# Re-ordered SBUF layout: small tensors, matmul operands and the per-iteration parameter tile placed at new addresses

A Trainium2 kernel in raw Bass, reviewed for correctness before it was run.

## The reference

~~~python
import jax, jax.numpy as jnp
from jax import lax
import numpy as np
D_MODEL = 1024
BATCH = 1
SEQ = 512
DEPTH = 1
N_MEM = 256
POOL_WIDTH = D_MODEL
POOL_WINDOWS = (2, 4, 8, 16)
POOL_GROUPS = len(POOL_WINDOWS)
POOL_GROUP_DIM = POOL_WIDTH // POOL_GROUPS
LRU_WIDTH = D_MODEL
LRU_HEADS = 8
LRU_HEAD_DIM = LRU_WIDTH // LRU_HEADS
LRU_CONV = 4
LRU_C = 8.0
SCONV_WIDTH = D_MODEL
SCONV_K = 3
N_BRANCH = 3
SPLIT_POINTS = (POOL_WIDTH,
                POOL_WIDTH + LRU_WIDTH,
                POOL_WIDTH + LRU_WIDTH + SCONV_WIDTH,
                POOL_WIDTH + LRU_WIDTH + 2 * SCONV_WIDTH,
                POOL_WIDTH + LRU_WIDTH + 3 * SCONV_WIDTH)
IN_COLS = POOL_WIDTH + LRU_WIDTH + 3 * SCONV_WIDTH + N_BRANCH * D_MODEL
X_HEADS = 4
X_HEAD_DIM = D_MODEL // X_HEADS
D_FF = -(-8 * D_MODEL // (3 * 256)) * 256
ALPHA = (2 * DEPTH) ** 0.25
BETA = (8 * DEPTH) ** -0.25
LN_EPS = 1e-5
kernel_name = "hybrid_pool_rglru_shortconv_deepnorm"
def layer_norm(x, g, b):
    xf = x.astype(jnp.float32)
    mu = jnp.mean(xf, axis=-1, keepdims=True)
    var = jnp.mean(jnp.square(xf - mu), axis=-1, keepdims=True)
    y = (xf - mu) * lax.rsqrt(var + LN_EPS)
    return (y * g.astype(jnp.float32) + b.astype(jnp.float32)).astype(x.dtype)
def causal_depthwise_conv(u, w):
    k, c = w.shape
    return lax.conv_general_dilated(
        u, w[:, None, :].astype(u.dtype), window_strides=(1,),
        padding=((k - 1, 0),), dimension_numbers=("NWC", "WIO", "NWC"),
        feature_group_count=c)
def multiscale_pool(u, pool_w, pool_scale):
    bsz, s, _ = u.shape
    uf = u.astype(jnp.float32)
    cs = jnp.cumsum(uf, axis=1)
    count = jnp.arange(1, s + 1, dtype=jnp.float32)[None, :, None]
    outs = []
    for g, win in enumerate(POOL_WINDOWS):
        sl = slice(g * POOL_GROUP_DIM, (g + 1) * POOL_GROUP_DIM)
        c = cs[..., sl]
        lag = jnp.pad(c, ((0, 0), (win, 0), (0, 0)))[:, :s]
        outs.append((c - lag) / jnp.minimum(count, float(win)) - uf[..., sl])
    p = jnp.stack(outs, axis=2).astype(u.dtype)
    y = jnp.einsum("bsgc,gcd->bsgd", p, pool_w).reshape(bsz, s, POOL_WIDTH)
    return y * pool_scale
def rg_lru(u, conv_w, conv_b, w_r, b_r, w_i, b_i, lam):
    v = causal_depthwise_conv(u, conv_w) + conv_b
    bsz, s, _ = v.shape
    vh = v.reshape(bsz, s, LRU_HEADS, LRU_HEAD_DIM)
    r = jax.nn.sigmoid(jnp.einsum("bshc,hcd->bshd", vh, w_r).reshape(bsz, s, LRU_WIDTH) + b_r)
    i = jax.nn.sigmoid(jnp.einsum("bshc,hcd->bshd", vh, w_i).reshape(bsz, s, LRU_WIDTH) + b_i)
    log_a = -LRU_C * r.astype(jnp.float32) * jax.nn.softplus(-lam.astype(jnp.float32))
    a = jnp.exp(log_a)
    bterm = jnp.sqrt(-jnp.expm1(2.0 * log_a)) * (i * v).astype(jnp.float32)
    def combine(left, right):
        a1, b1 = left
        a2, b2 = right
        return a1 * a2, a2 * b1 + b2
    _, h = lax.associative_scan(combine, (a, bterm), axis=1)
    return h.astype(u.dtype)
def gated_short_conv(b_gate, c_gate, h, conv_w, w_out):
    return (b_gate * causal_depthwise_conv(c_gate * h, conv_w)) @ w_out
def hybrid_mixer(x, w_in, b_in, pool_w, pool_scale, lru_conv_w, lru_conv_b,
                 lru_w_r, lru_b_r, lru_w_i, lru_b_i, lru_lambda, lru_w_out,
                 sconv_w, sconv_w_out, w_mix_out):
    bsz, s, _ = x.shape
    z = x @ w_in + b_in
    z_pool, z_lru, z_b, z_c, z_h, z_gate = jnp.split(z, SPLIT_POINTS, axis=-1)
    y_pool = multiscale_pool(z_pool, pool_w, pool_scale)
    y_lru = rg_lru(z_lru, lru_conv_w, lru_conv_b, lru_w_r, lru_b_r,
                   lru_w_i, lru_b_i, lru_lambda) @ lru_w_out
    y_conv = gated_short_conv(z_b, z_c, z_h, sconv_w, sconv_w_out)
    gates = jax.nn.sigmoid(z_gate).reshape(bsz, s, N_BRANCH, D_MODEL)
    merged = (gates[:, :, 0] * y_pool + gates[:, :, 1] * y_lru
              + gates[:, :, 2] * y_conv)
    return merged @ w_mix_out
def memory_cross_attention(x, mem, w_q, w_k, w_v, w_o):
    bsz, s, _ = x.shape
    m = mem.shape[1]
    q = (x @ w_q).reshape(bsz, s, X_HEADS, X_HEAD_DIM)
    k = (mem @ w_k).reshape(bsz, m, X_HEADS, X_HEAD_DIM)
    v = (mem @ w_v).reshape(bsz, m, X_HEADS, X_HEAD_DIM)
    scores = jnp.einsum("bshd,bmhd->bhsm", q, k).astype(jnp.float32) * (X_HEAD_DIM ** -0.5)
    p = jax.nn.softmax(scores, axis=-1).astype(x.dtype)
    o = jnp.einsum("bhsm,bmhd->bshd", p, v).reshape(bsz, s, D_MODEL)
    return o @ w_o
def swiglu(x, w_gate, w_up, w_down):
    return (jax.nn.silu(x @ w_gate) * (x @ w_up)) @ w_down
def setup_inputs(seed: int = 0) -> dict:
    key = jax.random.key(seed)
    ks = jax.random.split(key, 28)
    def nrm(k, shape, scale):
        return jax.random.normal(k, shape, jnp.float32) * scale
    a0 = jax.random.uniform(ks[12], (DEPTH, LRU_WIDTH), jnp.float32, 0.9, 0.999)
    sig = a0 ** (1.0 / LRU_C)
    lru_lambda = jnp.log(sig) - jnp.log1p(-sig)
    return {
        "x": nrm(ks[0], (BATCH, SEQ, D_MODEL), 1.0),
        "mem": nrm(ks[1], (BATCH, N_MEM, D_MODEL), 1.0),
        "w_in": nrm(ks[2], (DEPTH, D_MODEL, IN_COLS), D_MODEL ** -0.5),
        "b_in": nrm(ks[3], (DEPTH, IN_COLS), 0.02),
        "pool_w": nrm(ks[4], (DEPTH, POOL_GROUPS, POOL_GROUP_DIM, POOL_GROUP_DIM), POOL_GROUP_DIM ** -0.5),
        "pool_scale": 1.0 + nrm(ks[5], (DEPTH, POOL_WIDTH), 0.1),
        "lru_conv_w": nrm(ks[6], (DEPTH, LRU_CONV, LRU_WIDTH), LRU_CONV ** -0.5),
        "lru_conv_b": nrm(ks[7], (DEPTH, LRU_WIDTH), 0.02),
        "lru_w_r": nrm(ks[8], (DEPTH, LRU_HEADS, LRU_HEAD_DIM, LRU_HEAD_DIM), LRU_HEAD_DIM ** -0.5),
        "lru_b_r": nrm(ks[9], (DEPTH, LRU_WIDTH), 0.02),
        "lru_w_i": nrm(ks[10], (DEPTH, LRU_HEADS, LRU_HEAD_DIM, LRU_HEAD_DIM), LRU_HEAD_DIM ** -0.5),
        "lru_b_i": nrm(ks[11], (DEPTH, LRU_WIDTH), 0.02),
        "lru_lambda": lru_lambda,
        "lru_w_out": nrm(ks[13], (DEPTH, LRU_WIDTH, D_MODEL), LRU_WIDTH ** -0.5),
        "sconv_w": nrm(ks[14], (DEPTH, SCONV_K, SCONV_WIDTH), SCONV_K ** -0.5),
        "sconv_w_out": nrm(ks[15], (DEPTH, SCONV_WIDTH, D_MODEL), SCONV_WIDTH ** -0.5),
        "w_mix_out": nrm(ks[16], (DEPTH, D_MODEL, D_MODEL), BETA * D_MODEL ** -0.5),
        "xa_w_q": nrm(ks[17], (DEPTH, D_MODEL, D_MODEL), D_MODEL ** -0.5),
        "xa_w_k": nrm(ks[18], (DEPTH, D_MODEL, D_MODEL), D_MODEL ** -0.5),
        "xa_w_v": nrm(ks[19], (DEPTH, D_MODEL, D_MODEL), BETA * D_MODEL ** -0.5),
        "xa_w_o": nrm(ks[20], (DEPTH, D_MODEL, D_MODEL), BETA * D_MODEL ** -0.5),
        "ffn_w_gate": nrm(ks[21], (DEPTH, D_MODEL, D_FF), D_MODEL ** -0.5),
        "ffn_w_up": nrm(ks[22], (DEPTH, D_MODEL, D_FF), D_MODEL ** -0.5),
        "ffn_w_down": nrm(ks[23], (DEPTH, D_FF, D_MODEL), BETA * D_FF ** -0.5),
        "ln_g": 1.0 + nrm(ks[24], (DEPTH, 3, D_MODEL), 0.05),
        "ln_b": nrm(ks[25], (DEPTH, 3, D_MODEL), 0.02),
    }
def reference(x, mem, w_in, b_in, pool_w, pool_scale, lru_conv_w, lru_conv_b,
              lru_w_r, lru_b_r, lru_w_i, lru_b_i, lru_lambda, lru_w_out,
              sconv_w, sconv_w_out, w_mix_out, xa_w_q, xa_w_k, xa_w_v, xa_w_o,
              ffn_w_gate, ffn_w_up, ffn_w_down, ln_g, ln_b):
    for l in range(DEPTH):
        mix = hybrid_mixer(x, w_in[l], b_in[l], pool_w[l], pool_scale[l],
                           lru_conv_w[l], lru_conv_b[l], lru_w_r[l], lru_b_r[l],
                           lru_w_i[l], lru_b_i[l], lru_lambda[l], lru_w_out[l],
                           sconv_w[l], sconv_w_out[l], w_mix_out[l])
        x = layer_norm(ALPHA * x + mix, ln_g[l, 0], ln_b[l, 0])
        xa = memory_cross_attention(x, mem, xa_w_q[l], xa_w_k[l], xa_w_v[l], xa_w_o[l])
        x = layer_norm(ALPHA * x + xa, ln_g[l, 1], ln_b[l, 1])
        ff = swiglu(x, ffn_w_gate[l], ffn_w_up[l], ffn_w_down[l])
        x = layer_norm(ALPHA * x + ff, ln_g[l, 2], ln_b[l, 2])
    return x
_drawn_inputs = setup_inputs
def setup_inputs(seed=0):
    import zlib
    import numpy as np
    out = dict(_drawn_inputs(seed))
    spreads = {}
    factors = {'lru_b_r': 64.0, 'lru_b_i': 50.336}
    for name, (base, spread) in spreads.items():
        noise = np.random.default_rng([zlib.crc32(name.encode()), seed]).standard_normal(out[name].shape)
        drawn = base * np.exp(spread * noise) if base else spread * noise
        out[name] = __import__('jax').numpy.asarray(drawn.astype(out[name].dtype))
    for name, factor in factors.items():
        out[name] = (out[name] * factor).astype(out[name].dtype)
    return out
~~~

## The kernel before

This version passed the check below.

Parts that the change does not touch are left out, as marked.

~~~python
from contextlib import ExitStack
import concourse.bass as bass
from concourse import mybir
ALU = mybir.AluOpType
ACT = mybir.ActivationFunctionType
AX = mybir.AxisListType
F32 = mybir.dt.float32
F32R = mybir.dt.float32r
P = 128
SPLIT_SLOTS = 4
RAW_SLOTS = 2
LOOKAHEAD = SPLIT_SLOTS - 1
LN_EPS = 1e-5
POOL_WINDOWS = (2, 4, 8, 16)
POOL_PAD = max(POOL_WINDOWS)
LRU_TAPS = 4
SCONV_TAPS = 3
TINY = 2.0 ** -100
(B_POOL, B_LRU, B_B, B_C, B_H, B_GATE0, B_GATE1, B_GATE2, POOL_SCALE, LRU_W0, LRU_W1, LRU_W2, LRU_W3,
 LRU_B, RATE_R_B, RATE_I_B, LAMBDA, SC_W0, SC_W1, SC_W2, DECAY, DECAY_EXP) = range(22)
class Signal:
    def __init__(self, sem, credit=0):
        self.sem, self.credit = sem, credit
    def done(self, n):
        return n + (1 + self.credit)
def hybrid_layer(nc, x, mem, w_in, b_in, pool_w, pool_scale, lru_conv_w, lru_conv_b, lru_w_r, lru_b_r,
                 lru_w_i, lru_b_i, lru_lambda, lru_w_out, sconv_w, sconv_w_out, w_mix_out, xa_w_q,
                 xa_w_k, xa_w_v, xa_w_o, ffn_w_gate, ffn_w_up, ffn_w_down, ln_g, ln_b, out):
    _, SEQ, D = x.shape
    M = mem.shape[1]
    FF = ffn_w_gate.shape[2]
    DEPTH = w_in.shape[0]
    ALPHA = (2 * DEPTH) ** 0.25
    KT = D // P
    TT = SEQ // P
    MT = M // P
    HT = FF // P
    HEADS = 4
    HD = D // HEADS
    SCORE_SCALE = float(HD) ** -0.5
    GROUPS = len(POOL_WINDOWS)
    COLS = 2048 // KT
    HALF = D // 2
    assert DEPTH == 1 and SEQ == 512 and COLS == 256 and HD == 256 and D == 1024
    A_BODY, B_BODY, F_BODY, G_BODY = 12, 20, 4, 4
    A_ITERS, B_ITERS, F_ITERS = GROUPS, KT // 4, HT // 2
    HEAD_STEPS = 6
    A0 = 0
    B0 = A0 + A_BODY * A_ITERS
    C0 = B0 + B_BODY * B_ITERS
    D0 = C0 + KT
    E0 = D0 + HEAD_STEPS * HEADS
    F0 = E0 + KT
    G0 = F0 + F_BODY * F_ITERS
    G_ITERS = (HT - 6) // G_BODY
    G_TAIL = HT - G_ITERS * G_BODY
    STEPS = G0 + HT
    POOL_STEPS = (0, 1, 2, 3)
    S_UNIT = 3
    with ExitStack() as ctx:
        def sb(name, shape, dt=F32, where=ctx):
            return where.enter_context(nc.sbuf_tensor(name, shape, dt))
        def signal(name, credit=0):
            return Signal(ctx.enter_context(nc.semaphore(name)), credit)
        ident = sb("ident", [P, P])
        par = sb("par", [P, DECAY_EXP + 1, KT])
        corr = sb("corr", [P, GROUPS, POOL_PAD])
        inv_win = sb("inv_win", [P, GROUPS])
        xT_h = sb("xT_h", [P, KT, SEQ], F32R)
        xT_l = sb("xT_l", [P, KT, SEQ], F32R)
        raw = sb("raw", [P, RAW_SLOTS, 2048])
        wh = sb("wh", [P, SPLIT_SLOTS, 1024], F32R)
        wl = sb("wl", [P, SPLIT_SLOTS, 1024], F32R)
        act32 = sb("act32", [P, KT, SEQ])
        cur = sb("cur", [P, DECAY_EXP + 1, 2])
        cur_b = sb("cur_b", [P, 3, 4])
        soft = sb("soft", [P, 8, KT])
        sums = sb("sums", [P, TT, 2])
        neg_mean = sb("neg_mean", [P, TT])
        squares = sb("squares", [P, TT])
        dev = sb("dev", [P, TT])
        eps = sb("eps", [P, 1])
        rstd = sb("rstd", [P, TT])
        row_max = sb("row_max", [P, TT])
        neg_max = sb("neg_max", [P, TT])
        row_sum = sb("row_sum", [P, TT])
        inv_sum = sb("inv_sum", [P, TT])
        with ExitStack() as scope:
            lru_h = sb("lru_h", [P, KT, SEQ], F32R, scope)
            lru_l = sb("lru_l", [P, KT, SEQ], F32R, scope)
            cnv_h = sb("cnv_h", [P, KT, SEQ], F32R, scope)
            cnv_l = sb("cnv_l", [P, KT, SEQ], F32R, scope)
        with ExitStack() as scope:
            sb("lru_first", [P, KT - 2, SEQ], F32, scope)
            u1 = sb("u1", [P, POOL_PAD + SEQ], F32, scope)
            sb("to_cnv_h", [P, (2 * KT + KT - 2) * SEQ - (KT - 2) * SEQ - (POOL_PAD + SEQ)], F32, scope)
            ra1 = sb("ra1", [P, 2, SEQ], F32, scope)
            sb("cnv_first", [P, KT - 2, SEQ], F32, scope)
            si1 = sb("si1", [P, 2, SEQ], F32, scope)
        st_h = sb("st_h", [P, SPLIT_SLOTS, SEQ], F32R)
        st_l = sb("st_l", [P, SPLIT_SLOTS, SEQ], F32R)
        gb = sb("gb", [P, 2, D])
        xnat = sb("xnat", [P, TT, D])
        kT_h = sb("kT_h", [P, 2, M], F32R)
        kT_l = sb("kT_l", [P, 2, M], F32R)
        v_h = sb("v_h", [P, 2, MT, HD], F32R)
        v_l = sb("v_l", [P, 2, MT, HD], F32R)
        qT_h = sb("qT_h", [P, 2, SEQ], F32R)
        qT_l = sb("qT_l", [P, 2, SEQ], F32R)
        probs = sb("probs", [P, TT, M])
        silu = probs[:].rearrange("p t m -> p (t m)").rearrange("p (l s) -> p l s", l=2)
        scaled = probs[:].rearrange("p t m -> p (t m)")
        with ExitStack() as scope:
            u = (sb("u", [P, POOL_PAD + SEQ], F32, scope)[:], u1[:])
            ws = (sb("ws", [P, SEQ], F32, scope)[:], act32[:, KT - 1, :])
            p_h = sb("p_h", [P, 2, SEQ], F32R, scope)
            p_l = sb("p_l", [P, 2, SEQ], F32R, scope)
            zl = sb("zl", [P, LRU_TAPS - 1 + SEQ], F32, scope)
            v = sb("v", [P, 2, SEQ], F32, scope)
            vr_h = sb("vr_h", [P, 2, SEQ], F32R, scope)
            vr_l = sb("vr_l", [P, 2, SEQ], F32R, scope)
            c = sb("c", [P, 2, SEQ], F32, scope)
            ch = sb("ch", [P, SCONV_TAPS - 1 + SEQ], F32, scope)
            o = sb("o", [P, 2, SEQ], F32, scope)
            rt = (sb("rt", [P, SEQ], F32, scope)[:], ra1[:, 0, :])
            ae = (sb("ae", [P, SEQ], F32, scope)[:], ra1[:, 1, :])
            sq = (sb("sq", [P, SEQ], F32, scope)[:], si1[:, 0, :])
            ig = (sb("ig", [P, SEQ], F32, scope)[:], si1[:, 1, :])
        with ExitStack() as scope:
            gates = sb("gates", [P, 3, 2, SEQ], F32, scope)
            memT_h = sb("memT_h", [P, KT, M], F32R, scope)
            memT_l = sb("memT_l", [P, KT, M], F32R, scope)
            mem_nat = sb("mem_nat", [P, MT, D], F32, scope)
            pT_h = sb("pT_h", [P, MT, SEQ], F32R, scope)
            pT_l = sb("pT_l", [P, MT, SEQ], F32R, scope)
        with ExitStack() as scope:
            rows = sb("rows", [P, 2, P], F32, scope)
            tok1 = sb("tok1", [P, POOL_PAD], F32, scope)
        hidden = sb("hidden", [P, HT, SEQ])
        ps = ctx.enter_context(nc.psum_tensor("ps", [P, 8, 512], F32))
        x_in = [ctx.enter_context(nc.semaphore(f"x_in{t}")) for t in range(TT)]
        rows_in = ctx.enter_context(nc.semaphore("rows_in"))
        rows_in_act = ctx.enter_context(nc.semaphore("rows_in_act"))
        first_in = ctx.enter_context(nc.semaphore("first_in"))
        raw_in = [ctx.enter_context(nc.semaphore(f"raw_in{n}")) for n in range(RAW_SLOTS)]
        small_in = ctx.enter_context(nc.semaphore("small_in"))
        mem_in = ctx.enter_context(nc.semaphore("mem_in"))
        res_in = ctx.enter_context(nc.semaphore("res_in"))
        gb_in = ctx.enter_context(nc.semaphore("gb_in"))
        stored = ctx.enter_context(nc.semaphore("stored"))
        consts = signal("consts")
        ident_set = signal("ident_set")
        iv_done = signal("iv_done", 2)
        weights_used = signal("weights_used", SPLIT_SLOTS)
        par_full = signal("par_full")
        xt_full = signal("xt_full")
        tok_full = signal("tok_full")
        scores_full = signal("scores_full")
        q_first = signal("q_first")
        pT_full = signal("pT_full")
        pv_full = signal("pv_full")
        w_hi = signal("w_hi")
        xt_hi = signal("xt_hi")
        soft_exp = signal("soft_exp")
        zl_full = signal("zl_full")
        v_tap0 = signal("v_tap0")
        vr_hi = signal("vr_hi")
        u_full = signal("u_full")
        p_hi = signal("p_hi", 2)
        c_full = signal("c_full")
        r_full = signal("r_full")
        i_full = signal("i_full", 2)
        t_full = signal("t_full")
        e_full = signal("e_full")
        sq_full = signal("sq_full")
        o_tap0 = signal("o_tap0")
        gate_full = signal("gate_full", 3)
        st_hi = signal("st_hi")
        squares_done = signal("squares_done")
        dev_full = signal("dev_full")
        kT_hi = signal("kT_hi")
        v_hi = signal("v_hi")
        q_hi = signal("q_hi")
        exp_done = signal("exp_done")
        pT_hi = signal("pT_hi")
        silu_full = signal("silu_full", 1)
        w_lo = signal("w_lo", SPLIT_SLOTS)
        xt_lo = signal("xt_lo")
        par_done = signal("par_done")
# ... lines 190 to 214 left out
        CONV, POOL, LRU, SCONV, OUT, LN = 3, 3, 8, 3, 3, 4
# ... lines 216 to 221 left out
        LOADS = {"A": (0, 0, 3, 2), "B": (12, 8, 5, 5), "C": (22, 18, 0, 0), "D": (24, 20, 0, 0),
                 "E": (30, 26, 0, 0), "F": (32, 28, 1, 1), "G": (43, 39, 1, 1)}
        FIRST = {"A": A0, "B": B0, "C": C0, "D": D0, "E": E0, "F": F0, "G": G0}
        BODY = {"A": A_BODY, "B": B_BODY, "C": 0, "D": 0, "E": 0, "F": F_BODY, "G": G_BODY}
# ... lines 226 to 236 left out
        def raw_part(phase, s):
            r, half = s // 2 % RAW_SLOTS, s % 2
            size = 512 if is_small(phase, s) else 1024
            return raw[:, r, half * size:(half + 1) * size], size
        def param_rows():
            def tiles(w):
# ... lines 243 to 253 left out
        def _(sp):
# ... lines 255 to 258 left out
            def slot(unit):
                return raw[:, unit % RAW_SLOTS, :]
            def col_slot(unit):
                return slot(unit).rearrange("p (k n) -> p k n", k=KT)
            def row_slot(unit):
                return slot(unit).rearrange("p (k n) -> p k n", k=2)
            for t in range(TT):
                sp.dma_start(act32[:].rearrange("p k s -> p (k s)")[:, t * D:(t + 1) * D],
                             x[0, t * P:(t + 1) * P, :]).then_inc(x_in[t], 16)
                if t == 1:
# ... lines 269 to 321 left out
        def _(pool):
# ... lines 323 to 330 left out
            def split(n):
                pool.wait_ge(w_hi.sem, w_hi.done(n))
                pool.wait_ge(w_lo.sem, w_lo.done(n - 1))
                src = raw[:, n // 2 % RAW_SLOTS, n % 2 * 1024:(n % 2 + 1) * 1024]
                nc.gpsimd.tensor_tensor(wl[:, n % SPLIT_SLOTS, :], src, wh[:, n % SPLIT_SLOTS, :].bitcast(F32),
                                        ALU.subtract).then_inc(w_lo.sem, 1)
            split(A0)
# ... lines 338 to 362 left out
        def _(pe):
# ... lines 364 to 369 left out
            def col_unit(phase, it, unit, bank, mh, ml, width=SEQ, first=None):
                for half in range(2):
                    s = 2 * unit + half
                    weights_ready(phase, it, s)
                    h_, l_ = (w[:, s % SPLIT_SLOTS, :].rearrange("p (k n) -> p k n", k=4) for w in (wh, wl))
                    for l in range(2):
                        for k in range(4):
# ... lines 377 to 391 left out
            pe.wait_ge(consts.sem, consts.done(0))
            x_nat0 = act32[:].rearrange("p k s -> p (k s)").rearrange("p (t d) -> p t d", t=TT)
            def keep_busy(n):
                for _ in range(n):
# ... lines 396 to 403 left out
            def half_tokens(phase, unit, bank, part, between):
                tokens = slice(part * SEQ // 2, (part + 1) * SEQ // 2)
                for half in range(2):
                    s = 2 * unit + half
                    if part == 0:
                        weights_ready(phase, 0, s)
                    h_, l_ = (w[:, s, :].rearrange("p (k n) -> p k n", k=4) for w in (wh, wl))
                    for l in range(2):
                        for k in range(4):
                            kk = 4 * half + k
                            last = mm3(ps[:, bank + l, tokens],
                                       h_[:, k, l * P:(l + 1) * P], l_[:, k, l * P:(l + 1) * P],
                                       xT_h[:, kk, tokens], xT_l[:, kk, tokens], kk == 0, kk == KT - 1)
                    if part == 1:
                        last.then_inc(weights_used.sem, 1)
                    if (part, s) in between:
                        between[(part, s)]()
            def a_pass(i, first=False):
# ... lines 422 to 432 left out
                else:
                    pe.wait_ge(i_full.sem, i_full.done(i * 2 - 2))
                    col_unit("A", i, 0, 0, xT_h, xT_l)
                pe.wait_ge(i_full.sem, i_full.done(i * 2 - 1))
                col_unit("A", i, 1, 2, xT_h, xT_l)
                pe.wait_ge(sconv_step.sem, sconv_step.done(i * (2 * SCONV) - SCONV))
                col_unit("A", i, 2, 4, xT_h, xT_l)
                weights_ready("A", i, 6)
                pe.wait_ge(p_lo.sem, p_lo.done(j1))
                pe.wait_ge(par_done.sem, par_done.done(0))
                pe.wait_ge(out_step.sem, out_step.done(i * (2 * OUT) - OUT))
                h_, l_ = (w[:, 2, 0:512].rearrange("p (k n) -> p k n", k=2) for w in (wh, wl))
                for l in range(2):
                    for k in range(2):
                        last = mm3(ps[:, 6 + l, :], h_[:, k, l * P:(l + 1) * P], l_[:, k, l * P:(l + 1) * P],
                                   p_h[:, k, :], p_l[:, k, :], k == 0, k == 1)
                last.then_inc(weights_used.sem, 1)
                weights_ready("A", i, 7)
                pe.wait_ge(vr_lo.sem, vr_lo.done(j1))
                pe.wait_ge(u_full.sem, u_full.done(j1))
                for l in range(2):
                    for g in range(2):
                        at = (2 * g + l) * P
                        last = mm3(ps[:, 2 * l + g, :], wh[:, 3, at:at + P], wl[:, 3, at:at + P],
                                   vr_h[:, l, :], vr_l[:, l, :], True, True)
                last.then_inc(weights_used.sem, 1)
                pe.wait_ge(c_full.sem, c_full.done(j1))
                col_unit("A", i, 4, 4, xT_h, xT_l)
                pe.wait_ge(ypool.sem, ypool.done(j1))
                col_unit("A", i, 5, 6, xT_h, xT_l)
            a_pass(0, first=True)
            with pe.Fori(1, A_ITERS) as i:
                a_pass(i)
            with pe.Fori(0, B_ITERS) as i:
                pe.wait_ge(i_full.sem, i_full.done(KT - 2))
                pe.wait_ge(merge_step.sem, merge_step.done(i * 20 + (merge_at(-1, 1, 1))))
                col_unit("B", i, 0, 0, xT_h, xT_l)
                pe.wait_ge(i_full.sem, i_full.done(KT - 1))
                pe.wait_ge(merge_step.sem, merge_step.done(i * 20 + (merge_at(-1, 3, 1))))
                col_unit("B", i, 1, 2, xT_h, xT_l)
                pe.wait_ge(sconv_step.sem, sconv_step.done(SCONV * (KT - 1)))
                pe.wait_ge(gate_full.sem, gate_full.done(i * 12 - 3))
                col_unit("B", i, 2, 4, xT_h, xT_l)
                pe.wait_ge(out_step.sem, out_step.done(OUT * KT - 1))
                pe.wait_ge(gate_full.sem, gate_full.done(i * 12 - 1))
# ... lines 478 to 481 left out
                pe.wait_ge(gate_full.sem, gate_full.done(i * 12 + 3))
                col_unit("B", i, 5, 2, xT_h, xT_l)
                pe.wait_ge(gate_full.sem, gate_full.done(i * 12 + 5))
                col_unit("B", i, 6, 4, xT_h, xT_l)
                pe.wait_ge(merge_step.sem, merge_step.done(i * 20 + merge_at(0, 1, 1)))
                col_unit("B", i, 7, 6, xT_h, xT_l)
                pe.wait_ge(merge_step.sem, merge_step.done(i * 20 + merge_at(0, 3, 1)))
                col_unit("B", i, 8, 0, lru_h, lru_l)
# ... lines 490 to 495 left out
            def accumulate_half(slot, bank, t, half, start, stop):
                return mm3(ps[:, bank + half, :],
                           st_h[:, slot, t * P:(t + 1) * P], st_l[:, slot, t * P:(t + 1) * P],
                           wh[:, slot, half * HALF:(half + 1) * HALF], wl[:, slot, half * HALF:(half + 1) * HALF],
                           start, stop)
            def accumulate(slot, bank, t, start, stop):
# ... lines 502 to 507 left out
            def k_outer(phase, it, s, stage, start):
                k_ready(phase, it, s, stage)
                for t in range(TT):
                    last = accumulate(s % SPLIT_SLOTS, 2 * t, t, start, False)
                last.then_inc(weights_used.sem, 1)
            def turn_next(phase, t):
# ... lines 514 to 517 left out
            def last_four(phase, s0, stage0, t, bank):
                if phase == "G" and t == TT - 1:
                    for half in range(2):
                        for n in range(4):
                            last = accumulate_half((s0 + n) % SPLIT_SLOTS, bank, t, half, False, n == 3)
                        if half == 0:
                            last.then_inc(tok_full.sem, 1)
                    last.then_inc(weights_used.sem, 1)
                    return
                for n in range(4):
                    if n == 2 and t >= 2 and phase != "G":
                        turn_next(phase, t - 2)
                    if t == 0:
                        k_ready(phase, 0, s0 + n, stage0 + n)
                    last = accumulate((s0 + n) % SPLIT_SLOTS, bank, t, False, n == 3)
                    if t == TT - 1:
                        last.then_inc(weights_used.sem, 1)
# ... lines 535 to 563 left out
            for h in range(HEADS):
# ... lines 565 to 577 left out
                for half in range(2):
# ... lines 579 to 581 left out
                    weights_ready("D", 0, s)
                    h_, l_ = (w[:, s % SPLIT_SLOTS, :].rearrange("p (k n) -> p k n", k=4) for w in (wh, wl))
                    for m in range(MT):
                        for k in range(4):
# ... lines 586 to 592 left out
                else:
                    turn_probs(h - 1)
                    pe.wait_ge(q_lo.sem, q_lo.done(2 * h - 1))
                col_unit("D", 0, 3 * h + 2, 4, xT_h, xT_l, first=q_first)
                if h:
                    pe.wait_ge(kT_lo.sem, kT_lo.done(2 * h + 1))
# ... lines 599 to 636 left out
            with pe.Fori(1, F_ITERS) as i:
                pe.wait_ge(silu_full.sem, silu_full.done(i * 2 - 1))
                col_unit("F", i, 0, 0, xT_h, xT_l)
                pe.wait_ge(h_full.sem, h_full.done(i * 2 - 1))
                col_unit("F", i, 1, 2, xT_h, xT_l)
            for k in range(G_BODY):
                k_ready("G", 0, k, 2 * KT + k)
# ... lines 644 to 658 left out
        def _(act):
            def split(phase, it, s):
                s += LOOKAHEAD
                act.wait_ge(weights_used.sem, weights_used.done(step_no(phase, it, s - SPLIT_SLOTS)))
                if is_small(phase, s):
                    act.wait_ge(small_in, 48 * (it + 1))
                elif s % 2 == 0:
                    wait_raw(act, phase, it, s // 2)
                src, size = raw_part(phase, s)
                nc.scalar.activation(wh[:, s % SPLIT_SLOTS, 0:size], src, ACT.Copy).then_inc(w_hi.sem, 1)
            def turned(first, t, bank, dst, width):
                for half in range(2):
# ... lines 671 to 677 left out
            def stage_c(k):
                stage(lambda: act.wait_ge(merge_step.sem, merge_step.done(merge_at(k // 2, 4, k % 2))),
                      act32[:, k, :], k, k % SPLIT_SLOTS)
            def stage_e(k):
                stage(lambda: act.wait_ge(ot_full.sem, ot_full.done(k)), act32[:, k, :], k, k % SPLIT_SLOTS)
            def deviation(n, t, bank):
                tile = n * TT + t
# ... lines 685 to 695 left out
            for t in range(TT):
                turned(2 * t, t, 2 * t, xT_h, P)
                if t == 0:
                    act.wait_ge(first_in, 16)
                    nc.scalar.activation(wh[:, 0, :], raw[:, 0, 0:1024], ACT.Copy).then_inc(w_hi.sem, 1)
                if t == 2:
                    wait_raw(act, "A", 0, 0)
                    nc.scalar.activation(wh[:, 1, :], raw[:, 0, 1024:2048], ACT.Copy).then_inc(w_hi.sem, 1)
            split("A", 0, -1)
            act.wait_ge(soft_step.sem, soft_step.done(1))
            nc.scalar.activation(soft[:, 2, :], soft[:, 1, :], ACT.Exp).then_inc(soft_exp.sem, 1)
            def gate_chains(i):
                act.wait_ge(weights_used.sem, weights_used.done(step_no("A", i, 7)))
                act.wait_ge(lru_step.sem, lru_step.done(i * (2 * LRU) - 1))
                for l in range(2):
                    nc.scalar.activation(rt[l], ps[:, 2 * l, :], ACT.Sigmoid,
                                         bias=cur[:, RATE_R_B, l:l + 1]).then_inc(r_full.sem, 1)
                    nc.scalar.activation(ig[l], ps[:, 2 * l + 1, :], ACT.Sigmoid,
                                         bias=cur[:, RATE_I_B, l:l + 1]).then_inc(i_full.sem, 1)
                for l in range(2):
                    act.wait_ge(r_full.sem, r_full.done(i * 2 + l))
                    nc.scalar.activation(ae[l], rt[l], ACT.Exp,
                                         scale=cur[:, DECAY_EXP, l:l + 1]).then_inc(e_full.sem, 1)
                for l in range(2):
                    act.wait_ge(e_full.sem, e_full.done(i * 2 + l))
                    nc.scalar.activation(rt[l], rt[l], ACT.Tanh,
                                         scale=cur[:, DECAY, l:l + 1]).then_inc(t_full.sem, 1)
                for l in range(2):
                    act.wait_ge(lru_step.sem, lru_step.done(i * (2 * LRU) + l))
                    nc.scalar.activation(sq[l], sq[l], ACT.Sqrt).then_inc(sq_full.sem, 1)
            split("A", 0, 0)
            with act.Fori(0, A_ITERS) as i:
                for s in range(A_BODY):
                    if s:
                        split("A", i, s)
                    if s in (2, 3):
# ... lines 732 to 737 left out
                        nc.scalar.activation(zl[:, LRU_TAPS - 1:], ps[:, l, :], ACT.Identity,
                                             bias=cur[:, B_LRU, l:l + 1]).then_inc(zl_full.sem, 1)
                        act.wait_ge(zl_full.sem, zl_full.done(j))
                        act.wait_ge(iv_done.sem, iv_done.done(j - 2))
                        nc.scalar.activation(v[:, l, :], zl[:, 0:SEQ], ACT.Identity,
                                             scale=cur[:, LRU_W0, l:l + 1],
                                             bias=cur[:, LRU_B, l:l + 1]).then_inc(v_tap0.sem, 1)
                    if s in (3, 4):
                        j = i * 2 + (s - 3)
                        act.wait_ge(conv_step.sem, conv_step.done(j * CONV + 2))
                        nc.scalar.activation(vr_h[:, s - 3, :], v[:, s - 3, :], ACT.Copy).then_inc(vr_hi.sem, 1)
                    if s == 4:
                        act.wait_ge(weights_used.sem, weights_used.done(step_no("A", i, 3)))
                        for l in range(2):
                            j = i * 2 + l
                            act.wait_ge(pool_step.sem, pool_step.done(j * POOL - 4))
                            nc.scalar.activation(u[l][:, POOL_PAD:], ps[:, 2 + l, :], ACT.Identity,
                                                 bias=cur[:, B_POOL, l:l + 1]).then_inc(u_full.sem, 1)
                        for l in range(2):
                            j = i * 2 + l
                            act.wait_ge(pool_step.sem, pool_step.done(j * POOL + 2))
                            nc.scalar.activation(p_h[:, l, :], ws[l], ACT.Copy).then_inc(p_hi.sem, 1)
                    if s in (6, 7):
                        l = s - 6
# ... lines 762 to 764 left out
                        nc.scalar.activation(c[:, l, :], ps[:, 4 + l, :], ACT.Identity,
                                             bias=cur[:, B_C, l:l + 1]).then_inc(c_full.sem, 1)
                    if s == 8:
                        gate_chains(i)
                    if s in (10, 11):
# ... lines 770 to 773 left out
                        nc.scalar.activation(o[:, l, :], ch[:, 0:SEQ], ACT.Identity,
                                             scale=cur[:, SC_W0, l:l + 1]).then_inc(o_tap0.sem, 1)
                split("A", i, A_BODY)
            def b_pass(i, last=False):
# ... lines 778 to 886 left out
            with act.Fori(0, G_ITERS) as i:
                for s in range(G_BODY):
                    split("G", i, s)
                    nc.scalar.activation(st_h[:, (s + LOOKAHEAD) % SPLIT_SLOTS, :],
                                         hidden[:, i * G_BODY + (s + LOOKAHEAD), :], ACT.Copy).then_inc(st_hi.sem, 1)
            for s in range(G_ITERS * G_BODY, HT - LOOKAHEAD):
                split("G", 0, s)
                nc.scalar.activation(st_h[:, (s + LOOKAHEAD) % SPLIT_SLOTS, :],
                                     hidden[:, s + LOOKAHEAD, :], ACT.Copy).then_inc(st_hi.sem, 1)
            for t in range(TT):
                deviation(2, t, 2 * t)
        @block.vector
        def _(dve):
            def split(phase, it, s):
                s += LOOKAHEAD
                dve.wait_ge(w_hi.sem, w_hi.done(step_no(phase, it, s)))
                src, size = raw_part(phase, s)
                slot = s % SPLIT_SLOTS
                nc.vector.tensor_tensor(wl[:, slot, 0:size], src, wh[:, slot, 0:size].bitcast(F32),
                                        ALU.subtract).then_inc(w_lo.sem, 1)
            def turned(first, t, bank, dst_h, dst):
# ... lines 908 to 961 left out
            for t in range(TT):
                turned(2 * t, t, 2 * t, xT_h, xT_l)
                if t == 2:
                    dve.wait_ge(w_lo.sem, w_lo.done(A0))
# ... lines 966 to 972 left out
            def soft_op(ins):
                ins.then_inc(soft_step.sem, 1)
                dve.wait_ge(soft_step.sem, soft_step.done(n_soft[0]))
                n_soft[0] += 1
            neg, z, den, f, f2, acc = (soft[:, n, :] for n in (0, 2, 3, 5, 6, 7))
            soft_op(nc.vector.tensor_scalar(neg, par[:, LAMBDA, :], -1.0, None, ALU.mult))
            soft_op(nc.vector.tensor_tensor(soft[:, 1, :], neg, par[:, LAMBDA, :], ALU.min))
            dve.wait_ge(soft_exp.sem, soft_exp.done(0))
            soft_op(nc.vector.tensor_scalar(den, z, 2.0, None, ALU.add))
            soft_op(nc.vector.reciprocal(soft[:, 4, :], den))
            soft_op(nc.vector.tensor_tensor(f, z, soft[:, 4, :], ALU.mult))
            soft_op(nc.vector.tensor_tensor(f2, f, f, ALU.mult))
            soft_op(nc.vector.tensor_scalar(acc, f2, 1.0 / 17, None, ALU.mult))
# ... lines 986 to 990 left out
            soft_op(nc.vector.scalar_tensor_tensor(out=par[:, DECAY, :], in0=acc, scalar=8.0, in1=neg,
                                                   op0=ALU.mult, op1=ALU.add))
            soft_op(nc.vector.tensor_scalar(par[:, DECAY_EXP, :], par[:, DECAY, :], -2.0, None, ALU.mult))
            for l in range(2):
                nc.vector.memset(u[l][:, 0:POOL_PAD], 0.0).then_inc(pads.sem, 1)
# ... lines 996 to 999 left out
            def conv_taps(i, l):
                j = i * 2 + l
                dve.wait_ge(v_tap0.sem, v_tap0.done(j))
                for k in range(1, LRU_TAPS):
                    if k > 1:
                        dve.wait_ge(conv_step.sem, conv_step.done(j * CONV + (k - 2)))
                    nc.vector.scalar_tensor_tensor(out=v[:, l, :], in0=zl[:, k:k + SEQ],
                                                   scalar=cur[:, LRU_W0 + k, l:l + 1], in1=v[:, l, :],
                                                   op0=ALU.mult, op1=ALU.add).then_inc(conv_step.sem, 1)
            def v_low(i, l):
                dve.wait_ge(vr_hi.sem, vr_hi.done(i * 2 + l))
                nc.vector.tensor_tensor(vr_l[:, l, :], v[:, l, :], vr_h[:, l, :].bitcast(F32),
                                        ALU.subtract).then_inc(vr_lo.sem, 1)
            def pool_tile(i, l):
# ... lines 1014 to 1028 left out
            def pool_low(i, l):
                dve.wait_ge(p_hi.sem, p_hi.done(i * 2 + l))
                nc.vector.tensor_tensor(p_l[:, l, :], ws[l], p_h[:, l, :].bitcast(F32),
                                        ALU.subtract).then_inc(p_lo.sem, 1)
            def lru_clamp(i):
# ... lines 1034 to 1066 left out
            def sconv(i, l):
# ... lines 1068 to 1071 left out
                nc.vector.scalar_tensor_tensor(out=ch[:, SCONV_TAPS - 1:], in0=ps[:, 4 + l, :],
                                               scalar=cur[:, B_H, l:l + 1], in1=c[:, l, :], op0=ALU.add,
                                               op1=ALU.mult).then_inc(sconv_step.sem, 1)
                dve.wait_ge(o_tap0.sem, o_tap0.done(j))
                for k in range(1, SCONV_TAPS):
                    if k > 1:
                        dve.wait_ge(sconv_step.sem, sconv_step.done(j * SCONV + (k - 1)))
                    nc.vector.scalar_tensor_tensor(out=o[:, l, :], in0=ch[:, k:k + SEQ],
                                                   scalar=cur[:, SC_W0 + k, l:l + 1], in1=o[:, l, :],
                                                   op0=ALU.mult, op1=ALU.add).then_inc(sconv_step.sem, 1)
            def conv_out(i, l):
# ... lines 1083 to 1085 left out
                dve.wait_ge(sconv_step.sem, sconv_step.done(j * SCONV + 2))
                nc.vector.scalar_tensor_tensor(out=o[:, l, :], in0=ps[:, 6 + l, :], scalar=cur[:, B_B, l:l + 1],
                                               in1=o[:, l, :], op0=ALU.add, op1=ALU.mult).then_inc(out_step.sem, 1)
                hi, lo = (b[:, bass.ds(j, 1), :].rearrange("p k s -> p (k s)") for b in (cnv_h, cnv_l))
# ... lines 1090 to 1094 left out
            with dve.Fori(0, A_ITERS) as i:
                lag_at = dve.snap(POOL_PAD - (POOL_WINDOWS[0] << i))
                nc.vector.tensor_scalar(cur[:], par[:, :, bass.ds(i * 2, 2)], 1.0, None,
                                        ALU.mult).then_inc(cur_set.sem, 1)
                dve.wait_ge(cur_set.sem, cur_set.done(i))
                for s in range(A_BODY):
# ... lines 1101 to 1113 left out
                    if s == 7:
                        for l in range(2):
                            if l == 0:
                                dve.wait_ge(weights_used.sem, weights_used.done(step_no("A", i, 6)))
                            nc.vector.tensor_scalar(
                                act32[:, bass.ds(i * 2 + l, 1), :].rearrange("p k s -> p (k s)"),
                                ps[:, 6 + l, :], cur[:, POOL_SCALE, l:l + 1], None, ALU.mult).then_inc(ypool.sem, 1)
                    if s == 8:
                        lru_clamp(i)
# ... lines 1123 to 1131 left out
            def b_pass(i, last=False):
                nc.vector.tensor_scalar(cur_b[:], par[:, B_GATE0:B_GATE2 + 1, bass.ds(i * 4, 4)], 1.0, None,
                                        ALU.mult).then_inc(cur_b_set.sem, 1)
                def merge(q, step):
                    for l in range(2):
                        g0, g1, g2 = (gates[:, m, l, :] for m in range(3))
                        y = act32[:, bass.ds(i * 4 + (2 * q + l), 1), :].rearrange("p k s -> p (k s)")
                        before = merge_step.done(i * 20 + merge_at(q, step - 1, l))
                        if step == 0:
# ... lines 1141 to 1169 left out
                if last:
                    for k in range(LOOKAHEAD):
                        stage(act32[:, k, :], k, k)
                else:
                    split("B", i, B_BODY)
# ... lines 1175 to 1181 left out
            for s in range(5):
                split("C", 0, s)
                k = s + LOOKAHEAD
                stage(act32[:, k, :], k, k % SPLIT_SLOTS)
            layer_norm(0, 0, 0)
            layer_norm(0, 1, 2)
            turned(12, 0, 0, xT_h, xT_l)
            layer_norm(0, 2, 4)
            turned(14, 1, 2, xT_h, xT_l)
            layer_norm(0, 3, 6)
            def maxima(h):
# ... lines 1193 to 1212 left out
            def weighed(h):
                for d in range(2):
                    dve.wait_ge(pv_full.sem, pv_full.done(2 * h + d))
                    nc.vector.tensor_copy(act32[:, 2 * h + d, :], ps[:, d, :]).then_inc(ot_full.sem, 1)
            for h in range(HEADS):
                base = HEAD_STEPS * h
                for s in range(HEAD_STEPS):
                    if h or s > 2:
                        split("D", 0, base + s)
                    if s == 2:
# ... lines 1223 to 1226 left out
                        if h == 0:
                            turned(16, 2, 4, xT_h, xT_l)
                            dve.wait_ge(w_lo.sem, w_lo.done(D0 + POOL_STEPS[-1]))
                            split("D", 0, 1)
                            split("D", 0, 2)
                            turned(18, 3, 6, xT_h, xT_l)
                    if s == 4:
                        for m in range(MT):
# ... lines 1235 to 1240 left out
                if h == HEADS - 1:
                    for k in range(4):
                        stage(act32[:, k, :], KT + k, k)
                for d in range(2):
                    dve.wait_ge(q_hi.sem, q_hi.done(2 * h + d))
# ... lines 1246 to 1255 left out
            for s in range(1, 5):
                split("E", 0, s)
                k = s + LOOKAHEAD
                stage(act32[:, k, :], KT + k, k % SPLIT_SLOTS)
            layer_norm(1, 0, 2)
            layer_norm(1, 1, 4)
            turned(20, 0, 2, xT_h, xT_l)
            layer_norm(1, 2, 6, lambda: turned(22, 1, 4, xT_h, xT_l))
            layer_norm(1, 3, 0)
            turned(24, 2, 6, xT_h, xT_l)
            turned(26, 3, 0, xT_h, xT_l)
            def gate_and_up(i, first=0, stages=0, bank=2):
                for s in range(first, F_BODY):
# ... lines 1269 to 1281 left out
            with dve.Fori(0, G_ITERS) as i:
                for s in range(G_BODY):
                    split("G", i, s)
                    k = s + LOOKAHEAD
                    stage(hidden[:, bass.ds(i * G_BODY + k, 1), :].rearrange("p k s -> p (k s)"),
                          i * G_BODY + (2 * KT + k), k % SPLIT_SLOTS)
            for s in range(G_ITERS * G_BODY, HT - LOOKAHEAD):
                split("G", 0, s)
# ... lines 1290 to 1293 left out
_INS = ["x", "mem", "w_in", "b_in", "pool_w", "pool_scale", "lru_conv_w", "lru_conv_b", "lru_w_r", "lru_b_r",
        "lru_w_i", "lru_b_i", "lru_lambda", "lru_w_out", "sconv_w", "sconv_w_out", "w_mix_out", "xa_w_q",
        "xa_w_k", "xa_w_v", "xa_w_o", "ffn_w_gate", "ffn_w_up", "ffn_w_down", "ln_g", "ln_b"]
def kernel(**inputs):
# ... lines 1298 to 1302 left out
    for name in _INS:
        a = np.ascontiguousarray(inputs[name])
        arrays[f"in_{name}"] = a
        args.append(nc.dram_tensor(f"in_{name}", a.shape, mybir.dt.from_np(a.dtype), kind="ExternalInput").ap())
    out = nc.dram_tensor("out", arrays["in_x"].shape, F32, kind="ExternalOutput").ap()
# ... lines 1308 to 1310 left out
~~~

## The change

The change re-orders the SBUF allocations so that the large float32r matmul operands start on 2 KiB boundaries. Small constants and statistics come first, a `to_2k` pad follows, and then come `xT_h`, `xT_l`, `raw`, `wh`, `wl` and `act32`. Inside the phase A scope, `p_h`, `p_l`, `vr_h` and `vr_l` move to the front so that odd-sized tiles such as `zl` and `ch` do not displace them. `cur` and `soft` move behind `hidden`, so they no longer take space in the aligned head. No instruction, wait or semaphore count changes.

~~~diff
--- before.py
+++ after.py
@@ -65,17 +65,9 @@
         ident = sb("ident", [P, P])
         par = sb("par", [P, DECAY_EXP + 1, KT])
         corr = sb("corr", [P, GROUPS, POOL_PAD])
         inv_win = sb("inv_win", [P, GROUPS])
-        xT_h = sb("xT_h", [P, KT, SEQ], F32R)
-        xT_l = sb("xT_l", [P, KT, SEQ], F32R)
-        raw = sb("raw", [P, RAW_SLOTS, 2048])
-        wh = sb("wh", [P, SPLIT_SLOTS, 1024], F32R)
-        wl = sb("wl", [P, SPLIT_SLOTS, 1024], F32R)
-        act32 = sb("act32", [P, KT, SEQ])
-        cur = sb("cur", [P, DECAY_EXP + 1, 2])
         cur_b = sb("cur_b", [P, 3, 4])
-        soft = sb("soft", [P, 8, KT])
         sums = sb("sums", [P, TT, 2])
         neg_mean = sb("neg_mean", [P, TT])
         squares = sb("squares", [P, TT])
         dev = sb("dev", [P, TT])
@@ -84,8 +76,15 @@
         row_max = sb("row_max", [P, TT])
         neg_max = sb("neg_max", [P, TT])
         row_sum = sb("row_sum", [P, TT])
         inv_sum = sb("inv_sum", [P, TT])
+        sb("to_2k", [P, 8])
+        xT_h = sb("xT_h", [P, KT, SEQ], F32R)
+        xT_l = sb("xT_l", [P, KT, SEQ], F32R)
+        raw = sb("raw", [P, RAW_SLOTS, 2048])
+        wh = sb("wh", [P, SPLIT_SLOTS, 1024], F32R)
+        wl = sb("wl", [P, SPLIT_SLOTS, 1024], F32R)
+        act32 = sb("act32", [P, KT, SEQ])
         with ExitStack() as scope:
             lru_h = sb("lru_h", [P, KT, SEQ], F32R, scope)
             lru_l = sb("lru_l", [P, KT, SEQ], F32R, scope)
             cnv_h = sb("cnv_h", [P, KT, SEQ], F32R, scope)
@@ -110,16 +109,16 @@
         probs = sb("probs", [P, TT, M])
         silu = probs[:].rearrange("p t m -> p (t m)").rearrange("p (l s) -> p l s", l=2)
         scaled = probs[:].rearrange("p t m -> p (t m)")
         with ExitStack() as scope:
+            p_h = sb("p_h", [P, 2, SEQ], F32R, scope)
+            p_l = sb("p_l", [P, 2, SEQ], F32R, scope)
+            vr_h = sb("vr_h", [P, 2, SEQ], F32R, scope)
+            vr_l = sb("vr_l", [P, 2, SEQ], F32R, scope)
             u = (sb("u", [P, POOL_PAD + SEQ], F32, scope)[:], u1[:])
             ws = (sb("ws", [P, SEQ], F32, scope)[:], act32[:, KT - 1, :])
-            p_h = sb("p_h", [P, 2, SEQ], F32R, scope)
-            p_l = sb("p_l", [P, 2, SEQ], F32R, scope)
             zl = sb("zl", [P, LRU_TAPS - 1 + SEQ], F32, scope)
             v = sb("v", [P, 2, SEQ], F32, scope)
-            vr_h = sb("vr_h", [P, 2, SEQ], F32R, scope)
-            vr_l = sb("vr_l", [P, 2, SEQ], F32R, scope)
             c = sb("c", [P, 2, SEQ], F32, scope)
             ch = sb("ch", [P, SCONV_TAPS - 1 + SEQ], F32, scope)
             o = sb("o", [P, 2, SEQ], F32, scope)
             rt = (sb("rt", [P, SEQ], F32, scope)[:], ra1[:, 0, :])
@@ -136,8 +135,10 @@
         with ExitStack() as scope:
             rows = sb("rows", [P, 2, P], F32, scope)
             tok1 = sb("tok1", [P, POOL_PAD], F32, scope)
         hidden = sb("hidden", [P, HT, SEQ])
+        cur = sb("cur", [P, DECAY_EXP + 1, 2])
+        soft = sb("soft", [P, 8, KT])
         ps = ctx.enter_context(nc.psum_tensor("ps", [P, 8, 512], F32))
         x_in = [ctx.enter_context(nc.semaphore(f"x_in{t}")) for t in range(TT)]
         rows_in = ctx.enter_context(nc.semaphore("rows_in"))
         rows_in_act = ctx.enter_context(nc.semaphore("rows_in_act"))
~~~

## The check

The check is the build for the chip, then a run in the instruction-level simulator with its race detector on. The run must end, and the outputs must be finite and agree with the reference within bounds. The ways it can end:

A. it passes
B. a data race: two accesses to the same memory (SBUF, PSUM or DRAM) that nothing orders, a PSUM bank conflict among them
C. a semaphore race: a wait that different increments can meet, or an increment or clear that is not ordered with a wait and can change what the wait sees
D. deadlock or hang: instructions wait on each other for ever, whether the build finds the cycle, the simulator stops, or the run times out
E. NaN or inf turns up in an output or on the way
F. wrong values: finite, but they differ from the reference by more than the check allows
G. a read of memory that was never written or still holds another tile's data, or an access out of bounds
H. the build refuses the kernel: no space, an operand or instruction that the hardware rules do not allow, or a check of the builder such as low-precision accumulation
I. the chip stops the program with an error

## The review, before the run

Only addresses move, so every overlay has to be worked out again. Tensors opened in a `with ExitStack() as scope` block are released at its end, and the next block or `ctx` tensor starts at the same base. The kernel depends on this: `st_h` to `probs` sum to 65536 bytes per partition, exactly the size of `lru_h` to `cnv_l`.

**Region behind `probs` (base R), bytes per partition**
- `gates` scope: 12288 + 8192·3 + 4096·2 = 45056.
- `hidden`: 22·512·4 = 45056, so it ends at R+45056.
- Phase A scope: `p_h`, `p_l`, `vr_h`, `vr_l` 16384; `u` 2112; `ws` 2048; `zl` 2060; `v` 4096; `c` 4096; `ch` 2056; `o` 4096; `rt`, `ae`, `sq`, `ig` 8192. The sum is 45140, or 45184 if each tensor is rounded to 32 bytes.

The phase A scope is 84 to 128 bytes longer than `hidden`. Before the change nothing followed `hidden`, so the excess was harmless. Now `cur = sb("cur", [P, DECAY_EXP + 1, 2])` starts at R+45056. The last phase A tensor is `ig[0]`, and with 32-byte rounding it covers [R+43136, R+45184).

Columns 480..511 of `ig[0]` are therefore `cur` parameters 0 to 15, `B_POOL` to `RATE_I_B`. Without rounding the overlap is still 21 floats. Both tensors are live in phase A.

**Who writes, who reads, what orders them**
- `gate_chains(i)` writes `ig[0]` on ScalarE. Its waits are `weights_used` for step 7 and the previous trip's `lru_step`.
- On VectorE, `ypool` reads `cur[:, POOL_SCALE, l:l + 1]` after waiting only for `step_no("A", i, 6)`. Nothing ScalarE waits for before the `ig[0]` write depends on `ypool`. TensorE waits for `ypool` only before unit 5, after step 7. This read and that write are unordered on trip 0.
- On ScalarE itself, `rt[1]` takes `bias=cur[:, RATE_R_B, l:l + 1]` directly after the `ig[0]` write, with no wait on `i_full`. Under 32-byte rounding that scalar is `ig[0]` column 480+2·14+1 = 509. Elsewhere the kernel waits on its own semaphores for such cases, as with `zl_full` before `v`. The Trainium skill's VectorE page reports that a same-engine read-after-write without a semaphore can be stale, with a ScalarE `scale` operand among the measured cases.
- Later in the trip, `sconv` reads `B_H` and `conv_out` reads `B_B`. `cur` is refilled only at the top of the next trip, so these would use values of `ig[0]`. Values would be wrong as well, but the unordered pairs arise first.

**Checked and found safe**
- `soft` starts at R+45232 or later, past the end of the phase A scope.
- `hidden` and the `gates` scope end at R+45056 and do not touch `cur`.
- Capacity: about 100352 + 65536 + 45504 = 211392 bytes, below the roughly 208 KiB (212992) that the skill's SBUF page gives as usable.
- `gates` now covers `p_h`, `p_l` and `vr_h`. TensorE last reads these in steps 6 and 7 of phase A, and `gates` hold results of later phase B matmuls.
- `rows` and `tok1` now lie under `p_h`. `p_h` follows `u_full`, `cur` and `par`, so the parameter transposes come earlier.
- `c`, `ch`, `o`, `rt`, `ae`, `sq` and `ig` keep their offsets from R under 32-byte rounding, so overlays with `mem_nat`, `pT_h` and `pT_l` do not change.
- `u1`, `ra1` and `si1` depend only on the base of `lru_h`. Their relation to `lru` and `cnv` is unchanged.
- PSUM banks, semaphore counts, shapes and dtypes are untouched.

The place that deserves the least trust is `cur` behind `hidden`, against the tail of `ig[0]`.

Chances: A 4%, B 85%, C 1%, D 1%, E 1%, F 5%, G 1%, H 2%, I 0%.

Forecast: B

## The result

The version failed with a data race.

~~~text
RaceCondition: Single-core race (core 0)
WRITE(ig) without proper synchronization with prior op READ(cur) which is Activation instruction #33, but this WRITE is only synchronized with Activation instructions through #30.
Prior Instruction I-3920 : ACT Activation wait:S[sconv_step]>=R[Activation_tmp_3851] out=[dt.float32@c_set:[[1024, 128], [1, 512]]] in=[dt.float32@ps_set+2048:[[4096, 128], [1, 512]], dt.float32@cur_set+6:[[44, 128], [1, 1]], 1, 0] func=ActivationFunctionType.Identity  update:S[c_full]++1
Current Instruction I-3942 : ACT Activation out=[dt.float32@ig_set:[[512, 128], [1, 512]]] in=[dt.float32@ps_set+512:[[4096, 128], [1, 512]], dt.float32@cur_set+30:[[44, 128], [1, 1]], 1, 0] func=ActivationFunctionType.Sigmoid  update:S[i_full]++1
~~~

## The repair

A later version passed the same check. Against the failing version:

~~~diff
--- before.py
+++ after.py
@@ -130,18 +130,19 @@
             memT_h = sb("memT_h", [P, KT, M], F32R, scope)
             memT_l = sb("memT_l", [P, KT, M], F32R, scope)
             mem_nat = sb("mem_nat", [P, MT, D], F32, scope)
             pT_h = sb("pT_h", [P, MT, SEQ], F32R, scope)
             pT_l = sb("pT_l", [P, MT, SEQ], F32R, scope)
         with ExitStack() as scope:
             rows = sb("rows", [P, 2, P], F32, scope)
             tok1 = sb("tok1", [P, POOL_PAD], F32, scope)
         hidden = sb("hidden", [P, HT, SEQ])
+        sb("past_ig", [P, 32])
         cur = sb("cur", [P, DECAY_EXP + 1, 2])
         soft = sb("soft", [P, 8, KT])
         ps = ctx.enter_context(nc.psum_tensor("ps", [P, 8, 512], F32))
         x_in = [ctx.enter_context(nc.semaphore(f"x_in{t}")) for t in range(TT)]
         rows_in = ctx.enter_context(nc.semaphore("rows_in"))
         rows_in_act = ctx.enter_context(nc.semaphore("rows_in_act"))
         first_in = ctx.enter_context(nc.semaphore("first_in"))
         raw_in = [ctx.enter_context(nc.semaphore(f"raw_in{n}")) for n in range(RAW_SLOTS)]
         small_in = ctx.enter_context(nc.semaphore("small_in"))
~~~

## Why

**The fault.** The change places `cur = sb("cur", [P, DECAY_EXP + 1, 2])` directly behind `hidden = sb("hidden", [P, HT, SEQ])`. The phase A scope and `hidden` start at the same base R, because each `with ExitStack() as scope` block gives its space back at its end.

`hidden` takes 22·512·4 = 45056 bytes per partition. The phase A tensors sum to 45140 bytes, or 45184 if each one is rounded to 32 bytes. The last of them is `ig[0]`, so its tail reaches 84 to 128 bytes past the end of `hidden`. That is where `cur` now begins. Before the change nothing was allocated behind `hidden`, and the same excess did no harm.

**The message.**
- The current instruction writes `ig`, reads `ps_set+512` (bank 1) and takes its bias at `cur_set+30`. `RATE_I_B` is 15, so element 30 is `l = 0`: this is the `ig[0]` sigmoid in `gate_chains`.
- The prior instruction reads `ps_set+2048` (bank 4) with its bias at `cur_set+6`, writes `c` and increments `c_full`. `B_C` is 3, so this is the `c[:, l, :]` activation with `l = 0`, issued at `s == 6`.
- Element 6 of `cur` lies under the tail of `ig[0]` with or without rounding: 32 or 21 floats are shared.

Both instructions are on ScalarE, and the earlier one reads what the later one overwrites.

**Why "through #30".** Before the write, `gate_chains` waits for `weights_used` of step 7. TensorE has by then passed `pe.wait_ge(p_lo.sem, p_lo.done(j1))`. `pool_low` in turn waits for `p_hi`, which ScalarE raises with its `p_h` activations at `s == 4`. Taking `j1` as the second half's index (its definition is left out), the last ScalarE instruction known to be complete is the second `p_h` copy.

In the code shown, ScalarE then issues the split at `s == 5`, the split at `s == 6`, and the first `c` activation. If the `p_h` copy is #30, the `c` activation is #33, which fits the message. No wait before the `ig[0]` write covers the `c_full` increment. The old layout needed none, since `ig` and `cur` were separate.

**Values.** The race report came first, but the overlap is also a corruption. In the code shown, `cur` is refilled only at the top of each `dve.Fori(0, A_ITERS)` trip. `conv_out` reads `cur[:, B_B, l:l + 1]` (elements 4 and 5) after `sconv`. `sconv` needs `o_tap0`, which ScalarE issues at `s in (10, 11)`, behind `gate_chains`. It would use what phase A left in the tail of `ig[0]` as a bias. No run shows this, because the detector stopped first.

**The repair.** The single line `sb("past_ig", [P, 32])` puts 128 bytes between `hidden` and `cur`. `cur` then starts at R+45184, the end of `ig[0]` under 32-byte rounding and 44 bytes past it without rounding. The two tensors no longer share bytes, so both the unordered pairs and the overwritten parameters go away. This is a cure, not a silenced check. `soft` moves by the same 128 bytes but was already clear of the scope. The repair touches no instruction, wait or semaphore.

**Not settled.** The allocator's rounding is not shown. The run also does not show whether the other unordered pairs, such as VectorE's `ypool` read of `POOL_SCALE`, would have been reported in turn.

## On a chip

Yes, by the code: `ig[0]` overwrites `B_B` and other parameters in `cur` that the same trip still reads, so `conv_out` would compute with values of `ig[0]`, and nothing shown would raise an error. The reported pair alone, an earlier ScalarE read followed by a later ScalarE write, may be harmless: the Trainium skill's PSUM page calls ScalarE's queue strict FIFO, and nothing shown measures that hazard. No chip run is shown.

## The review in hindsight

The review was right in cause and letter. The deciding step was adding up both tenants of base R: "The phase A scope is 84 to 128 bytes longer than `hidden`", followed by the remark that nothing used to follow `hidden`. It also named the last tensor, `ig[0]`, and the `cur` elements beneath it.

One flaw is real. For unordered pairs it looked at VectorE's `ypool` read and, on ScalarE, only at reads that come after the `ig[0]` write ("`rt[1]` takes `bias=cur[:, RATE_R_B, l:l + 1]` directly after the `ig[0]` write"). The tool stopped on an earlier ScalarE read, the `c` activation's `cur[:, B_C, l:l + 1]`. The waits at the head of `gate_chains` show this pair too: `weights_used` for step 7 and the previous trip's `lru_step` both leave the current trip's `c_full` uncovered.

The warning that values would be wrong as well, with the race coming first, agrees with the result as far as the run goes.

## What to carry to other kernels

When scoped allocations share a base, the next tensor outside them starts at that same base, and a tensor placed behind it starts after its length, not after the longest scope. Whenever a tensor is moved behind such a group, add up the bytes of every member, odd-sized tiles and rounding included, and compare the longest with the new start. Then list every access to both overlapping tensors, same-engine reads before a write included: here the race detector reported a pair on ScalarE alone, because no wait covered the earlier instruction.
